# A change to a kernel

A Trainium2 kernel in Tile for eight cores. Each change is traced through the code before it is run; then its result is given, and at the end why.

## The inputs

From the reference program:

~~~python
D_MODEL = 2048
BATCH = 1
SEQ = 256
DEPTH = 1
EPS = 1e-6
SSM_D_INNER = 2 * D_MODEL
SSM_HEAD_DIM = 64
SSM_N_HEADS = SSM_D_INNER // SSM_HEAD_DIM
SSM_N_GROUPS = 8
SSM_HEADS_PER_GROUP = SSM_N_HEADS // SSM_N_GROUPS
SSM_D_STATE = 128
SSM_CONV = 4
SSM_CHUNK = 128
SSM_CONV_DIM = SSM_D_INNER + 2 * SSM_N_GROUPS * SSM_D_STATE
SSM_PROJ = SSM_D_INNER + SSM_CONV_DIM + SSM_N_HEADS
GDN_N_HEADS = 16
GDN_HEAD_K = 128
GDN_HEAD_V = 256
GDN_KEY_DIM = GDN_N_HEADS * GDN_HEAD_K
GDN_VAL_DIM = GDN_N_HEADS * GDN_HEAD_V
GDN_CONV = 4
GDN_CHUNK = 64
GDN_CONV_DIM = 2 * GDN_KEY_DIM + GDN_VAL_DIM
GDN_PROJ = GDN_CONV_DIM + GDN_VAL_DIM + 2 * GDN_N_HEADS
N_BRANCHES = 2
GATE_PROJ = N_BRANCHES * D_MODEL
IN_PROJ = SSM_PROJ + GDN_PROJ + GATE_PROJ
PEER_HEADS = 8
PEER_N_KEYS = 128
PEER_N_EXPERTS = PEER_N_KEYS * PEER_N_KEYS
PEER_D_KEY = 256
PEER_HALF = PEER_D_KEY // 2
PEER_TOPK = 16
PEER_TOKEN_BLOCK = 128
kernel_name = "hybrid_ssd_gdn_peer_block"
~~~

The reference program's inputs, by name, type and shape, before any split over the cores:

~~~text
x: bfloat16 [1, 256, 2048]
mix_norm_w: bfloat16 [1, 2048]
w_in: bfloat16 [1, 2048, 26720]
gate_b: bfloat16 [1, 2, 2048]
ssm_conv_w: bfloat16 [1, 4, 6144]
ssm_conv_b: bfloat16 [1, 6144]
ssm_dt_bias: bfloat16 [1, 64]
ssm_a_log: bfloat16 [1, 64]
ssm_d: bfloat16 [1, 64]
ssm_norm_w: bfloat16 [1, 4096]
gdn_conv_w: bfloat16 [1, 4, 8192]
gdn_dt_bias: bfloat16 [1, 16]
gdn_a_log: bfloat16 [1, 16]
gdn_norm_w: bfloat16 [1, 256]
w_branch_ssm: bfloat16 [1, 4096, 2048]
w_branch_gdn: bfloat16 [1, 4096, 2048]
w_out: bfloat16 [1, 2048, 2048]
ffn_norm_w: bfloat16 [1, 2048]
peer_w_q: bfloat16 [1, 2048, 2048]
peer_sub_keys: bfloat16 [1, 8, 2, 128, 128]
peer_u: bfloat16 [1, 16384, 2048]
peer_v: bfloat16 [1, 16384, 2048]
final_norm_w: bfloat16 [2048]
~~~

## The kernel

This version passes the check below. Parts that the changes do not touch are left out, as marked.

~~~python
from concourse import mybir
import concourse.bass as bass
from concourse.masks import make_identity
from concourse.kernels.custom_comms.mesh import (
    tile_mesh_allgather_device,
    tile_mesh_alltoall_device,
)
ACT = mybir.ActivationFunctionType
ALU = mybir.AluOpType
AX = mybir.AxisListType
F32 = mybir.dt.float32
BF16 = mybir.dt.bfloat16
I32 = mybir.dt.int32
U32 = mybir.dt.uint32
GRP = [list(range(8))]
EPS = 1e-6
GB = 10304
def input_shard_spec():
    c8 = ("core_a", "core_b", "hbm")
    return {
        "w_branch_ssm": (None, None, c8),
        "w_branch_gdn": (None, None, c8),
# ... lines 23 to 35 left out
DBG = None
def kernel(tc, ins, outs):
    nc = tc.nc
    V, S, G, T, SY = nc.vector, nc.scalar, nc.gpsimd, nc.tensor, nc.sync
    out = outs[0]
    pid = nc.partition_id()
    pid_s = pid
    def dump(name, ap, shape, dt=F32):
        if DBG is not None:
            d = nc.dram_tensor("dbg_" + name, list(shape), dt)
            G.dma_start(out=d[tuple(slice(None) for _ in shape)], in_=ap)
            DBG.append("dbg_" + name)
    from contextlib import ExitStack
    with ExitStack() as es:
        cst = es.enter_context(tc.tile_pool(name="cst", bufs=1))
        wp = es.enter_context(tc.tile_pool(name="wp", bufs=1))
        ur = es.enter_context(tc.tile_pool(name="ur", bufs=2))
        mid_es = ExitStack()
        mid = mid_es.enter_context(tc.tile_pool(name="mid", bufs=1))
        wk = mid_es.enter_context(tc.tile_pool(name="wk", bufs=2))
        ps = es.enter_context(tc.psum_pool(name="ps", bufs=3))
        ps2 = es.enter_context(tc.psum_pool(name="ps2", bufs=2))
        def rsqrt(x, shape):
            a = wk.tile(list(shape), F32, name="rq_a", tag="rqa", bufs=4)
            b = wk.tile(list(shape), F32, name="rq_b", tag="rqb", bufs=4)
            ai = a[:].bitcast(I32)
            V.tensor_scalar(ai, x.bitcast(I32), 1, None, ALU.logical_shift_right)
            V.tensor_scalar(ai, ai, -1.0, float(0x5F3759DF), ALU.mult, ALU.add)
            for it in range(2):
                V.scalar_tensor_tensor(b[:], a[:], -0.5, a[:], ALU.mult, ALU.mult)
                V.tensor_tensor(b[:], b[:], x, ALU.mult)
                V.scalar_tensor_tensor(x if it == 1 else a[:], b[:], 1.5, a[:], ALU.add, ALU.mult)
        def acc():
            return ps.tile([128, 512], F32, name="acc", tag="acc")
        def ch():
            return ps.tile([128, 512], F32, name="ch", tag="ch")
        def tpb(dt=BF16):
            return ps2.tile([128, 8, 128], dt, name="tpb", tag="tpb")
        def W16(name, slot):
            return wp.tile([128, 8192], BF16, name=name, tag=f"s{slot}")
        xst = W16("xst", 6)
        xs = xst[:, 0:4096].rearrange("p (a b) -> p a b", a=2)
        xn = xst[:, 4096:8192].rearrange("p (a b) -> p a b", a=2)
        xv = ins["x"][0].rearrange("(tt p) d -> p tt d", p=128)
        for tt in range(2):
            SY.dma_start(out=xs[:, tt, :], in_=xv[:, tt, :])
        cw = ur.tile([4, 2048], BF16, name="cw", tag="u")
        gcw = ins["gdn_conv_w"][0]
        scw = ins["ssm_conv_w"][0]
        scb = ins["ssm_conv_b"]
        mwr = wk.tile([32, 128], BF16, name="mwr", bufs=1)
        S.dma_start(out=mwr[0:16, :], in_=ins["mix_norm_w"][0].rearrange("(a b) -> a b", a=16))
        for (src, base, w, o) in ((gcw, 0, 256, 0), (gcw, 2048, 256, 256), (gcw, 4096, 512, 512),
                                  (scw, 0, 512, 1024), (scw, 4096, 128, 1536), (scw, 5120, 128, 1664)):
            S.dma_start(out=cw[0:4, o:o + w], in_=src[:, bass.ds(pid_s * w + base, w)])
        win = ins["w_in"][0].rearrange("(ko p) n -> p ko n", p=128)
        wsm = cst.tile([128, 16, 12], BF16, name="wsm")
        SY.dma_start(out=wsm[:, :, 0:8], in_=win[:, :, bass.ds(pid * 8 + 10240, 8)])
        SY.dma_start(out=wsm[:, :, 8:10], in_=win[:, :, bass.ds(pid * 2 + GB + 12304, 2)])
        SY.dma_start(out=wsm[:, :, 10:12], in_=win[:, :, bass.ds(pid * 2 + GB + 12288, 2)])
        sb12 = cst.tile([128, 12], BF16, name="sb12")
        V.memset(sb12[:], 0.0)
        al10 = cst.tile([128, 10], BF16, name="al10")
        SY.dma_start(out=sb12[:, 0:8], in_=ins["ssm_dt_bias"][0].partition_broadcast(128))
        SY.dma_start(out=sb12[:, 8:10], in_=ins["gdn_dt_bias"][0].partition_broadcast(128))
        SY.dma_start(out=al10[:, 0:8], in_=ins["ssm_a_log"][0].partition_broadcast(128))
        SY.dma_start(out=al10[:, 8:10], in_=ins["gdn_a_log"][0].partition_broadcast(128))
        def load_w(cols, t):
            n = sum(w for _, _, w in cols)
            tv = t[:, 0:16 * n].rearrange("p (ko n) -> p ko n", ko=16)
            o = 0
            for base, mul, w in cols:
                for kh in range(2):
                    SY.dma_start(out=tv[:, kh * 8:kh * 8 + 8, o:o + w],
                                 in_=win[:, kh * 8:kh * 8 + 8, bass.ds(pid * mul + base, w)])
                o += w
            return tv
        w_qk = load_w([(GB, 256, 256), (GB + 2048, 256, 256)], W16("w_qk", 0))
        brow = mid.tile([1, 768], BF16, name="brow")
        for (base, w, o) in ((0, 512, 0), (4096, 128, 512), (5120, 128, 640)):
            G.dma_start(out=brow[0:1, o:o + w], in_=scb[:, bass.ds(pid * w + base, w)])
        gnw = cst.tile([128, 256], BF16, name="gnw")
        SY.dma_start(out=gnw[:], in_=ins["gdn_norm_w"][0].partition_broadcast(128))
        itm = ur.tile([128, 1024], I32, name="itm", tag="u")
        iv = itm[:].rearrange("p (a b) -> p a b", a=8)
        skr = iv[:, 7, :].bitcast(BF16).rearrange("p (a b) -> p a b", a=2)
        SY.dma_start(out=skr, in_=ins["peer_sub_keys"][0, 0].rearrange("p k d -> k p d"))
        gbr = cw[0:2, 1792:2048]
        SY.dma_start(out=gbr, in_=ins["gate_b"][0])
        w_x = load_w([(4096, 512, 512)], W16("w_x", 2))
        bct = W16("bct", 3)
        w_bc = load_w([(8192, 128, 128), (9216, 128, 128)], bct)
        w_v = load_w([(GB + 4096, 512, 512)], W16("w_v", 1))
        dsk = cst.tile([128, 8], BF16, name="dsk")
        SY.dma_start(out=dsk[:], in_=ins["ssm_d"][0].partition_broadcast(128))
        snw = cst.tile([128, 512], BF16, name="snw")
        SY.dma_start(out=snw[:], in_=ins["ssm_norm_w"][0].partition_broadcast(128))
        w_zs = load_w([(0, 512, 512)], W16("w_zs", 4))
        w_zg = load_w([(GB + 8192, 512, 512)], W16("w_zg", 5))
        w_gt = load_w([(22624, 256, 256), (24672, 256, 256)], W16("w_gt", 6))
        ident = cst.tile([128, 128], BF16, name="ident")
        make_identity(nc, ident[:])
        onesf = cst.tile([128, 128], F32, name="onesf")
        V.memset(onesf[:], 1.0)
        onesb = cst.tile([1, 256], BF16, name="onesb")
        V.memset(onesb[:], 1.0)
        tri = cst.tile([128, 128], F32, name="tri")
        G.affine_select(tri[:], onesf[:], pattern=[[1, 128]], compare_op=ALU.is_ge, fill=0.0, base=0, channel_multiplier=-1)
        maskU = cst.tile([128, 128], BF16, name="maskU")
        V.memset(maskU[:], 0.0)
        G.affine_select(maskU[:], maskU[:], pattern=[[1, 128]], compare_op=ALU.is_ge, fill=-30000.0, base=0, channel_multiplier=-1)
        ii, jj, xr = iv[:, 0, :], iv[:, 1, :], iv[:, 2, :]
        G.iota(ii, pattern=[[1, 128]], base=0, channel_multiplier=0)
        G.iota(jj, pattern=[[0, 128]], base=0, channel_multiplier=1)
        iob = cst.tile([128, 128], BF16, name="iob")
        V.tensor_copy(iob[:], ii)
        iof16 = cst.tile([128, 16], F32, name="iof16")
        V.tensor_copy(iof16[:], ii[:, 0:16])
        mixT = cst.tile([128, 16], F32, name="mixT")
        pt = tpb()
        T.transpose(pt[:, 0, 0:16], mwr[0:16, :], ident[0:16, 0:16])
        V.tensor_copy(mixT[:], pt[:, 0, 0:16])
        xnT = bct[:, 4096:8192].rearrange("p (a b) -> p a b", a=16)
        ss = cst.tile([128, 2], F32, name="ss")
        ss2 = cst.tile([128, 2, 2], F32, name="ss2")
        for tt in range(2):
            S.activation(xn[:, tt, 0:1024], xs[:, tt, 0:1024], ACT.Square, accum_out=ss2[:, tt, 0:1])
            V.scalar_tensor_tensor(xn[:, tt, 1024:2048], xs[:, tt, 1024:2048], 1.0, xs[:, tt, 1024:2048], ALU.mult, ALU.mult, accum_out=ss2[:, tt, 1:2])
            V.tensor_tensor(ss[:, tt:tt + 1], ss2[:, tt, 0:1], ss2[:, tt, 1:2], ALU.add)
            V.tensor_scalar(ss[:, tt:tt + 1], ss[:, tt:tt + 1], 1.0 / 2048, EPS, ALU.mult, ALU.add)
            rsqrt(ss[:, tt:tt + 1], [128, 1])
            V.tensor_scalar(xn[:, tt, :], xs[:, tt, :], ss[:, tt:tt + 1], None, ALU.mult)
            for hf in range(2):
                pt = tpb()
                for k in range(8):
                    ko = hf * 8 + k
                    T.transpose(pt[:, k, :], xn[:, tt, ko * 128:(ko + 1) * 128], ident[:])
                if hf == 0 or tt == 0:
                    V.tensor_tensor(xnT[:, hf * 8:hf * 8 + 8, tt * 128:(tt + 1) * 128], pt[:],
                                    mixT[:, hf * 8:hf * 8 + 8].unsqueeze(2).to_broadcast([128, 8, 128]), ALU.mult)
                else:
                    for k in range(8):
                        ko = hf * 8 + k
                        S.mul(xnT[:, ko, tt * 128:(tt + 1) * 128], pt[:, k, :], mixT[:, ko:ko + 1])
        negA = cst.tile([128, 10], F32, name="negA")
        S.activation(negA[:], al10[:], ACT.Exp)
        V.tensor_scalar(negA[:], negA[:], -1.0, None, ALU.mult)
        pss = ch()
        for tt in range(2):
            for ko in range(16):
                T.matmul(pss[:, tt * 12:tt * 12 + 12], xnT[:, ko, tt * 128:(tt + 1) * 128], wsm[:, ko, :], start=ko == 0, stop=ko == 15)
        sm = cst.tile([128, 2, 12], F32, name="sm")
        V.tensor_tensor(sm[:], pss[:, 0:24].rearrange("p (a b) -> p a b", a=2), sb12[:].unsqueeze(1).to_broadcast([128, 2, 12]), ALU.add)
        sp = cst.tile([128, 2, 10], F32, name="sp")
        S.activation(sp[:], sm[:, :, 0:10], ACT.Softplus)
        beta = cst.tile([128, 2, 2], F32, name="beta")
        S.activation(beta[:], sm[:, :, 10:12], ACT.Tanh, scale=0.5)
        V.tensor_scalar(beta[:], beta[:], 0.5, 0.5, ALU.mult, ALU.add)
        dta = cst.tile([128, 2, 10], F32, name="dta")
        V.tensor_tensor(dta[:], sp[:], negA[:].unsqueeze(1).to_broadcast([128, 2, 10]), ALU.mult)
        pcs = ch()
        for tt in range(2):
            T.matmul(pcs[:, tt * 20:tt * 20 + 10], tri[:], dta[:, tt, :], start=True, stop=True)
            T.matmul(pcs[:, tt * 20 + 10:tt * 20 + 20], onesf[:], dta[:, tt, :], start=True, stop=True)
        cs = cst.tile([128, 2, 20], F32, name="cs")
        V.tensor_copy(cs[:], pcs[:, 0:40].rearrange("p (a b) -> p a b", a=2))
        ecs = cst.tile([128, 2, 10], F32, name="ecs")
        S.activation(ecs[:], cs[:, :, 0:10], ACT.Exp)
        tend = cst.tile([128, 2, 10], F32, name="tend")
        V.tensor_tensor(tend[:], cs[:, :, 10:20], cs[:, :, 0:10], ALU.subtract)
        S.activation(tend[:], tend[:], ACT.Exp)
        def decay(tt, h0, n, d):
            R = ch()
            Rv = R[:, 0:n * 128].rearrange("p (a b) -> p a b", a=n)
            T.matmul(Rv, ident[:], maskU[:].unsqueeze(1).to_broadcast([128, n, 128]), start=True, stop=False)
            for i in range(n):
                T.matmul(Rv[:, i, :], dta[:, tt, h0 + i:h0 + i + 1].to_broadcast([128, 128]), tri[:], start=False, stop=i == n - 1)
            df = wk.tile([128, 4, 128], F32, name="df", tag="f2k", bufs=2)
            V.tensor_tensor(df[:, 0:n, :], Rv, cs[:, tt, h0:h0 + n].unsqueeze(2).to_broadcast([128, n, 128]), ALU.subtract)
            S.activation(d, df[:, 0:n, :], ACT.Exp)
        dec = mid.tile([128, 2, 10, 128], BF16, name="dec")
        for tt in range(2):
            decay(tt, 8, 2, dec[:, tt, 8:10, :])
        cwT = cst.tile([128, 14, 4], F32, name="cwT")
        dgt = W16("diag", 7)
        diag = dgt[:, 0:14 * 4 * 128].rearrange("p (j k c) -> p j k c", j=14, k=4)
        pt = tpb()
        for j in range(14):
            T.transpose(pt[:, 0, j * 4:j * 4 + 4], cw[:, j * 128:(j + 1) * 128], ident[0:4, 0:4])
        V.tensor_copy(cwT[:], pt[:, 0, 0:56].rearrange("p (j k) -> p j k", j=14))
        for j in range(14):
            for k in range(4):
                (V if j < 8 else G).tensor_scalar(diag[:, j, k, :], ident[:], cwT[:, j, k:k + 1], None, ALU.mult)
        Mk = mid.tile([128, 7, 128], BF16, name="Mk")
        V.tensor_tensor(xr, ii, jj, ALU.bitwise_xor)
        for k in range(7):
            sh = iv[:, 3 + k % 4, :]
            V.tensor_scalar(sh, xr, k, None, ALU.logical_shift_right)
            V.tensor_scalar(Mk[:, k, :], sh, 1, None, ALU.is_equal)
        gb = cst.tile([128, 2, 2], F32, name="gb")
        pt = tpb()
        for ct in range(2):
            T.transpose(pt[:, ct, 0:2], gbr[:, ct * 128:(ct + 1) * 128], ident[0:2, 0:2])
            V.tensor_scalar(gb[:, :, ct], pt[:, ct, 0:2], 0.5, None, ALU.mult)
        skT = cst.tile([128, 2, 128], F32, name="skT")
        pt = tpb()
        for p in range(2):
            T.transpose(pt[:, p, :], skr[:, p, :], ident[:])
        V.tensor_copy(skT[:], pt[:, 0:2, :])
        pT = mid.tile([128, 14, 260], BF16, name="pT")
        G.memset(pT[:, :, 0:3], 0.0)
        ev = [0]
        def evac(o, i):
            ev[0] += 1
            if ev[0] % 2:
                V.tensor_copy(o, i)
            else:
                S.copy(o, i)
        def projT(w, wo, j):
            a = acc()
            for ko in range(16):
                T.matmul(a[:, 0:256], w[:, ko, wo:wo + 128], xnT[:, ko, :], start=ko == 0, stop=ko == 15)
            evac(pT[:, j, 3:259], a[:, 0:256])
        def projN(w, tt):
            a = acc()
            for ko in range(16):
                T.matmul(a[:], xnT[:, ko, tt * 128:(tt + 1) * 128], w[:, ko, :], start=ko == 0, stop=ko == 15)
            return a
        def convN(js, tt, dst, bias):
            a = acc()
            for n, j in enumerate(js):
                sl = a[:, n * 128:(n + 1) * 128]
                for k in range(4):
                    T.matmul(sl, pT[:, j, tt * 128 + k:tt * 128 + k + 128], diag[:, j, k, :], start=k == 0, stop=(k == 3 and not bias))
                if bias:
                    T.matmul(sl, onesb[0:1, 0:128], brow[0:1, (j - 8) * 128:(j - 7) * 128], start=False, stop=True)
            S.activation(dst, a[:, 0:len(js) * 128], ACT.Silu)
        def convT(j, dst):
            a = acc()
            for k in range(4):
                T.matmul(a[:, 0:256], diag[:, j, k, :], pT[:, j, k:k + 256], start=k == 0, stop=False)
            T.matmul(a[:, 0:256], brow[0:1, (j - 8) * 128:(j - 7) * 128], onesb[0:1, :], start=False, stop=True)
            S.activation(dst, a[:, 0:256], ACT.Silu)
        qk = mid.tile([128, 2, 512], BF16, name="qk")
        vv = mid.tile([128, 2, 512], BF16, name="vv")
        xx = mid.tile([128, 2, 512], BF16, name="xx")
        Bn = mid.tile([128, 128], BF16, name="Bn")
        BT = mid.tile([128, 256], BF16, name="BT")
        CT = mid.tile([128, 256], BF16, name="CT")
        for j in range(4):
            projT(w_qk, j * 128, j)
        for tt in range(2):
            for h0 in (0, 4):
                decay(tt, h0, 4, dec[:, tt, h0:h0 + 4, :])
        for tt in range(2):
            convN([0, 1, 2, 3], tt, qk[:, tt, :], False)
        LT = mid.tile([128, 4, 128], BF16, name="LT")
        AT = mid.tile([128, 4, 128], BF16, name="AT")
        kdec = mid.tile([128, 2, 128], BF16, name="kdec")
        gq = mid.tile([128, 2, 2, 128], BF16, name="gq")
        rqk = cst.tile([128, 2, 4], F32, name="rqk")
        rkb = cst.tile([128, 2, 2], F32, name="rkb")
        rkbg = cst.tile([128, 2, 2], F32, name="rkbg")
        rqg = cst.tile([128, 2, 2], F32, name="rqg")
        rke = cst.tile([128, 2, 2], F32, name="rke")
        for tt in range(2):
            sq = wk.tile([128, 512], F32, name="sq", tag="f2k", bufs=2)
# ... lines 303 to 313 left out
            for h in range(2):
                q_ = qk[:, tt, h * 128:(h + 1) * 128]
                k_ = qk[:, tt, 256 + h * 128:256 + (h + 1) * 128]
                nn = wk.tile([128, 5, 128], BF16, name="nn")
# ... lines 318 to 330 left out
                nT = wk.tile([128, 3, 128], BF16, name="nT")
# ... lines 332 to 340 left out
        for tt in range(2):
            L2 = LT[:, tt * 2:tt * 2 + 2, :]
            X = wk.tile([128, 2, 128], BF16, name=f"X{tt}")
            XT = wk.tile([128, 2, 128], BF16, name=f"XT{tt}")
            for k in range(7):
                ck = wk.tile([128, 2, 128], BF16, name=f"ck{tt}", bufs=2)
# ... lines 347 to 357 left out
                P1 = wk.tile([128, 2, 128], BF16, name=f"P1{tt}", tag=f"P1{tt}", bufs=2)
# ... lines 359 to 364 left out
                if k < 6:
                    for i in range(2):
                        T.matmul(z3[:, i, :], XT[:, i, :], P1[:, i, :], start=True, stop=True)
                    Xn = wk.tile([128, 2, 128], BF16, name=f"X{tt}")
                    V.tensor_tensor(Xn[:], X[:], z3, ALU.add)
                XTn = wk.tile([128, 2, 128], BF16, name=f"XT{tt}")
                V.tensor_tensor(XTn[:], XT[:], z2, ALU.add)
                XT = XTn
                if k < 6:
                    X = Xn
            XTs.append(XT)
        yT = cst.tile([128, 2, 2, 4, 128], BF16, name="yT")
# ... lines 377 to 380 left out
        def finish_y(y, br, tt):
            pt = tpb()
            for j in range(4):
                T.transpose(pt[:, j, :], y[:, j * 128:(j + 1) * 128], ident[:])
            V.tensor_copy(yT[:, br, tt, :, :], pt[:, 0:4, :])
            tile_mesh_allgather_device(tc, yflat[br][:, tt], yT[:, br, tt, :, :].rearrange("p a b -> p (a b)"),
                                       "R p f -> S p R f", replica_groups=GRP)
# ... lines 388 to 394 left out
        for tt in range(2):
            convN([8, 9, 10, 11], tt, xx[:, tt, :], True)
        h0 = mid.tile([128, 512], BF16, name="h0")
        ysum = []
        for tt in range(2):
            pcb = ch()
            T.matmul(pcb[:, 0:128], BT[:, tt * 128:(tt + 1) * 128], CT[:, tt * 128:(tt + 1) * 128], start=True, stop=True)
            cb = wk.tile([128, 128], BF16, name="cb")
            V.tensor_copy(cb[:], pcb[:, 0:128])
            x3 = xx[:, tt, :].rearrange("p (a b) -> p a b", a=8)
            xdt = wk.tile([128, 8, 64], BF16, name="xdt", tag="b1k", bufs=4)
            V.tensor_tensor(xdt[:], x3, sp[:, tt, 0:8].unsqueeze(2).to_broadcast([128, 8, 64]), ALU.mult)
            py = ch()
            for q in range(2):
                sc = wk.tile([128, 4, 128], BF16, name="sc", tag="b1k", bufs=4)
# ... lines 410 to 413 left out
            y1 = wk.tile([128, 512], F32, name="y1", tag="y1", bufs=2)
            V.tensor_tensor(y1[:].rearrange("p (a b) -> p a b", a=8), x3, dsk[:].unsqueeze(2).to_broadcast([128, 8, 64]), ALU.mult)
            V.tensor_tensor(y1[:], y1[:], py[:], ALU.add)
            if tt == 0:
                xde = wk.tile([128, 8, 64], BF16, name="xde", tag="b1k", bufs=4)
# ... lines 419 to 422 left out
            else:
                p_f = ch()
                T.matmul(p_f[:], CT[:, 128:256], h0[:], start=True, stop=True)
                yo = wk.tile([128, 512], F32, name="sq", tag="f2k", bufs=2)
# ... lines 427 to 433 left out
        for tt in range(2):
# ... lines 435 to 437 left out
        vn = mid.tile([128, 2, 512], BF16, name="vn")
        S1 = mid.tile([128, 2, 256], BF16, name="S1")
        osum = pT[:].rearrange("p a b -> p (a b)")[:, 0:2048].bitcast(F32).rearrange("p (a b) -> p a b", a=2)
        for tt in range(2):
            rhs = vb[:, 0, :]
            if tt == 1:
# ... lines 444 to 446 left out
                r = wk.tile([128, 512], BF16, name="r", tag="b1k", bufs=4)
# ... lines 448 to 464 left out
            oss = wk.tile([128, 2], F32, name="oss")
            for h in range(2):
                jk = wk.tile([128, 512], BF16, name="jk", tag="b1k", bufs=4)
# ... lines 468 to 472 left out
        for tt in range(2):
            a = projN(w_zs, tt)
            wz = wk.tile([128, 512], BF16, name="wz", tag="b1k", bufs=4)
# ... lines 476 to 478 left out
            oss = wk.tile([128, 2], F32, name="oss")
            jk = wk.tile([128, 512], BF16, name="jk", tag="b1k", bufs=4)
# ... lines 481 to 483 left out
            y = wk.tile([128, 512], BF16, name="y", tag="b1k", bufs=4)
            V.scalar_tensor_tensor(y[:], y1[:], oss[:, 0:1], snw[:], ALU.mult, ALU.mult)
            finish_y(y, 0, tt)
        for tt in range(2):
            a = projN(w_zg, tt)
            wz = wk.tile([128, 512], BF16, name="wz", tag="b1k", bufs=4)
            S.activation(wz[:], a[:], ACT.Silu)
            y = wk.tile([128, 512], BF16, name="y", tag="b1k", bufs=4)
# ... lines 492 to 495 left out
        def stage_ur(i):
            t = ur.tile([128, 2048], BF16, name="u", tag="u")
            SY.dma_start(out=t[:], in_=uv[i])
            urow[i] = t[:]
        def stage4(i0, slot):
            tv = W16(f"ust{i0}", slot)[:].rearrange("p (a d) -> p a d", a=4)
            for k in range(4):
                SY.dma_start(out=tv[:, k, :], in_=uv[i0 + k])
                urow[i0 + k] = tv[:, k, :]
        def load_b(nm, slot):
            tv = W16(nm, slot)[:].rearrange("p (k n) -> p k n", k=32)
            src = ins[nm][0].rearrange("(k p) n -> p k n", p=128)
            for q in range(2):
                SY.dma_start(out=tv[:, q * 16:q * 16 + 16, :], in_=src[:, q * 16:q * 16 + 16, :])
            return tv
# ... lines 511 to 516 left out
        xres = cst.tile([128, 512], BF16, name="xres")
        wff = cst.tile([128, 512], BF16, name="wff")
        fwB = cst.tile([128, 512], BF16, name="fwB")
# ... lines 520 to 526 left out
        selz = cst.tile([128, 240], BF16, name="selz")
        V.memset(selz[:], 0.0)
        m32 = cst.tile([128, 128], F32, name="m32")
        with nc.allow_low_precision(reason="0/1 sums"):
            V.tensor_reduce(selz[:, 112:128], ident[:].rearrange("p (r c) -> p c r", r=8), AX.X, ALU.add)
            tm32 = wk.tile([128, 32], F32, name="tm32", bufs=1)
            V.tensor_reduce(tm32[:], ident[:].rearrange("p (r c) -> p c r", r=4), AX.X, ALU.add)
        V.tensor_scalar(m32[:].rearrange("p (r c) -> p r c", r=4), tm32[:].unsqueeze(1).to_broadcast([128, 4, 32]), 1.0 / 2048, None, ALU.mult)
        gT = cst.tile([128, 2, 2, 256], BF16, name="gT")
        mid_es.close()
        l8 = es.enter_context(tc.tile_pool(name="l8", bufs=1, reuse_waits="tile"))
        wk = es.enter_context(tc.tile_pool(name="wk2", bufs=2, reuse_waits="tile"))
        def A8(name, slot, shape, dt=BF16):
            return l8.tile(shape, dt, name=name, tag=f"l{slot}")
        ET = mybir.EngineType
        es.enter_context(tc.manual_schedule(engines={ET.PE, ET.DVE, ET.Activation, ET.SP}))
        for g in range(2):
            for ct in range(2):
                a = acc()
                for ko in range(16):
                    T.matmul(a[:, 0:256], w_gt[:, ko, g * 256 + ct * 128:g * 256 + ct * 128 + 128], xnT[:, ko, :], start=ko == 0, stop=ko == 15)
                S.activation(gT[:, g, ct, :], a[:, 0:256], ACT.Tanh, bias=gb[:, g, ct:ct + 1], scale=0.5)
            V.tensor_scalar(gT[:, g, :, :], gT[:, g, :, :], 0.5, 0.5, ALU.mult, ALU.add)
        wo = A8("wo", 2, [128, 2, 2048])
        SY.dma_start(out=wo[:], in_=ins["w_out"][0].rearrange("(c p) n -> p c n", p=128))
        wq = A8("wq", 3, [128, 16, 256])
        SY.dma_start(out=wq[:], in_=ins["peer_w_q"][0].rearrange("(k p) n -> p k n", p=128))
        UT = [None] * 4
        UTSLOT = (3, 6, 7, 4)
        def utr(i):
            q = i // 4
            if UT[q] is None:
                UT[q] = W16(f"UT{q}", UTSLOT[q])[:].rearrange("p (k e) -> p k e", k=16)
            for hf in range(2):
                pt = ps.tile([128, 8, 128], BF16, name="ut", tag="acc")
                for k in range(8):
                    ko = hf * 8 + k
                    T.transpose(pt[:, k, :], urow[i][:, ko * 128:(ko + 1) * 128], ident[:])
                evac(UT[q][:, hf * 8:hf * 8 + 8, (i % 4) * 128:(i % 4 + 1) * 128], pt[:])
        tm = wk.tile([128, 2, 256], F32, name="tm", tag="t2k", bufs=3)
        for ct in range(2):
            a = ch()
# ... lines 569 to 572 left out
        mix = wk.tile([128, 2, 256], BF16, name="mix", bufs=1)
        pw = A8("pw", 0, [128, 2, 2048])
        red2 = A8("red2", 1, [128, 2, 2048])
        for tt in range(2):
            sl = slice(tt * 128, (tt + 1) * 128)
            for ct in range(2):
                a = ch()
                for k in range(32):
                    T.matmul(a[:, 0:128], wbg[:, k, ct * 128:(ct + 1) * 128], yall[1][:, tt, k // 4, k % 4, :], start=k == 0, stop=k == 31)
                t = wk.tile([128, 128], F32, name="tms")
# ... lines 583 to 591 left out
        for i in range(2):
            utr(i)
        stage_ur(14)
        stage_ur(15)
        for i in range(2, 6):
            utr(i)
        ph = ch()
        T.matmul(ph[:], ident[:], xres[:], start=True, stop=False)
        for tt in range(2):
            for b in range(4):
                s = b * 32 + tt * 16
                T.matmul(ph[:], selz[:, 112 - s:240 - s], red2[:, tt, b * 512:(b + 1) * 512], start=False, stop=tt == 1 and b == 3)
        hs1 = wk.tile([128, 1], F32, name="hs1", bufs=1)
        hjk = wk.tile([128, 512], BF16, name="hjk", tag="jk1", bufs=1)
        S.activation(hjk[:], ph[:], ACT.Square, accum_out=hs1[:])
        def tok_rs(s):
            p_ = ch()
            T.matmul(p_[:, 0:1], m32[:], s[:], start=True, stop=True)
            V.tensor_scalar(s[:], p_[:, 0:1], EPS, None, ALU.add)
            rsqrt(s[:], [128, 1])
        tok_rs(hs1)
        hnr = wk.tile([128, 512], BF16, name="hnr", tag="r1", bufs=1)
        V.scalar_tensor_tensor(hnr[:], ph[:], hs1[:], wff[:], ALU.mult, ALU.mult)
        utr(6)
        utr(7)
        hhl = wk.tile([128, 2, 512], BF16, name="hhl", bufs=1)
        hnl = wk.tile([128, 512], BF16, name="hnl", bufs=1)
        pt = tpb()
        for j in range(4):
            T.transpose(pt[:, j, :], hnr[:, j * 128:(j + 1) * 128], ident[:])
        V.tensor_copy(hnl[:], pt[:, 0:4, :].rearrange("p a b -> p (a b)"))
        hnT = A8("hnT", 2, [128, 8, 512])
        tile_mesh_allgather_device(tc, hnT[:], hnl[:], "R p f -> S p R f", replica_groups=GRP)
        S.copy(hhl[:, 0, :], ph[:])
        V.tensor_tensor(hhl[:, 1, :], ph[:], hhl[:, 0, :], ALU.subtract)
        hv = hnT[:].rearrange("p r (j b t) -> p r j b t", j=4, b=4)
        for i in range(8, 13):
            utr(i)
        def hn(ko):
            return hv[:, :, ko % 4, ko // 4, :]
        def v3(a):
            return a.rearrange("p (r t) -> p r t", r=8)
        qT = wk.tile([128, 2, 256], F32, name="qT", tag="t2k", bufs=3)
        for p in range(2):
            a = ch()
            for ko in range(16):
                T.matmul(v3(a[:, 0:256]), wq[:, ko, p * 128:(p + 1) * 128], hn(ko), start=ko == 0, stop=ko == 15)
            S.copy(qT[:, p, :].rearrange("p (u r t) -> p r u t", u=2, r=8), a[:, 0:256].rearrange("p (r u t) -> p r u t", r=8, u=2))
        gall = A8("gall", 3, [128, 2, 128, 16])
        gin = A8("gin", 1, [128, 2, 8, 256])
        coef = A8("coef", 0, [128, 16, 256])
        def umm(i):
            a = acc()
            for ko in range(16):
                T.matmul(v3(a[:, 0:256]), UT[i // 4][:, ko, (i % 4) * 128:(i % 4 + 1) * 128], hn(ko), start=ko == 0, stop=ko == 15)
            S.activation(coef[:, i, :].rearrange("p (u r t) -> p r u t", u=2, r=8), a[:, 0:256].rearrange("p (r u t) -> p r u t", r=8, u=2), ACT.Gelu)
        vt = []
        vsrc = ins["peer_v"][0].rearrange("(i p) d -> p i d", p=128)
        VSLOT = (5, 2, 0, 1)
        def vload(p):
            q, h = divmod(p, 2)
            if h == 0:
                vt.append(W16(f"V{q}", VSLOT[q])[:].rearrange("p (i d) -> p i d", i=4))
            tv = vt[q]
            SY.dma_start(out=tv[:, h * 2:h * 2 + 2, :], in_=vsrc[:, q * 4 + h * 2:q * 4 + h * 2 + 2, :])
        def scores(tt):
            psc = ch()
            for p in range(2):
                T.matmul(psc[:, p * 128:(p + 1) * 128], qT[:, p, tt * 128:(tt + 1) * 128], skT[:, p, :], start=True, stop=True)
            sc = wk.tile([128, 2, 128], F32, name="sc2", tag="t1k", bufs=4)
            S.copy(sc[:], psc[:, 0:256].rearrange("p (a b) -> p a b", a=2))
            return sc
        def top16(vals, v, ix, n):
            V.max(v[:, 0:8], vals)
            V.max_index(ix[:, 0:8], v[:, 0:8], vals)
            c2 = wk.tile([128, 256], F32, name="c2", tag="t1k", bufs=4)
            V.match_replace(c2[:, 0:n], v[:, 0:8], vals, -3e38)
            V.max(v[:, 8:16], c2[:, 0:n])
            V.max_index(ix[:, 8:16], v[:, 8:16], c2[:, 0:n])
        def route(tt, sc):
            v16 = wk.tile([128, 2, 16], F32, name="v16")
            i16 = wk.tile([128, 2, 16], U32, name="i16")
            for p in range(2):
                top16(sc[:, p, :], v16[:, p, :], i16[:, p, :], 128)
            i16f = wk.tile([128, 2, 16], F32, name="i16f")
            V.tensor_copy(i16f[:], i16[:])
            cand = wk.tile([128, 16, 16], F32, name="cand", tag="t1k", bufs=4)
            V.tensor_tensor(cand[:], v16[:, 0, :].unsqueeze(2).to_broadcast([128, 16, 16]),
                            v16[:, 1, :].unsqueeze(1).to_broadcast([128, 16, 16]), ALU.add)
            tv_ = wk.tile([128, 16], F32, name="tv")
            ti_ = wk.tile([128, 16], U32, name="ti")
            top16(cand[:].rearrange("p a b -> p (a b)"), tv_[:], ti_[:], 256)
            info = wk.tile([128, 3, 16], BF16, name="info")
            gx = wk.tile([128, 16], F32, name="gx")
            gs = wk.tile([128, 1], F32, name="gs")
            V.tensor_scalar(gs[:], tv_[:, 0:1], -1.0, None, ALU.mult)
            S.activation(gx[:], tv_[:], ACT.Exp, bias=gs[:])
            ab = wk.tile([128, 2, 16], U32, name="ab")
            V.tensor_scalar(ab[:, 0, :], ti_[:], 4, None, ALU.logical_shift_right)
            V.tensor_scalar(ab[:, 1, :], ti_[:], 15, None, ALU.bitwise_and)
            abf = wk.tile([128, 2, 16], F32, name="abf")
            V.tensor_copy(abf[:], ab[:])
            for w in range(2):
                oh = wk.tile([128, 16, 16], F32, name="oh", tag="t1k", bufs=4)
                V.tensor_tensor(oh[:], abf[:, w, :].unsqueeze(2).to_broadcast([128, 16, 16]),
                                iof16[:].unsqueeze(1).to_broadcast([128, 16, 16]), ALU.is_equal)
                V.tensor_tensor(oh[:], oh[:], i16f[:, w, :].unsqueeze(1).to_broadcast([128, 16, 16]), ALU.mult)
                with nc.allow_low_precision(reason="indices up to 127 are exact in bf16"):
                    V.tensor_reduce(info[:, w, :], oh[:], AX.X, ALU.add)
            gs2 = wk.tile([128, 1], F32, name="gs2")
            V.tensor_reduce(gs2[:], gx[:], AX.X, ALU.add)
            V.reciprocal(gs2[:], gs2[:])
            V.tensor_scalar(info[:, 2, :], gx[:], gs2[:], None, ALU.mult)
            return info
        slots = {}
        def send_info(tt, info):
            pt = tpb()
            for w in range(3):
                T.transpose(pt[0:16, w, :], info[:, w, :], ident[:])
            i48 = wk.tile([16, 3, 128], BF16, name="i48")
            V.tensor_copy(i48[:], pt[0:16, 0:3, :])
            slot = wk.tile([128, 3, 16], BF16, name="slot")
            tile_mesh_alltoall_device(tc, slot[:], i48[:], "R k v (S t) -> S (R k) v t", replica_groups=GRP)
            slots[tt] = slot
        def slf_of(tt):
            slf = wk.tile([128, 3, 16], F32, name="slf")
            V.tensor_copy(slf[:], slots[tt][:])
            return slf
        def gates(tt, slf, t4):
            pg = ch()
            for t in range(4):
                tk = t4 * 4 + t
                A_ = wk.tile([128, 128], BF16, name="A_", bufs=4)
                B_ = wk.tile([128, 128], BF16, name="B_", bufs=4)
                V.tensor_scalar(A_[:], iob[:], slf[:, 0, tk:tk + 1], slf[:, 2, tk:tk + 1], ALU.is_equal, ALU.mult)
                V.tensor_scalar(B_[:], iob[:], slf[:, 1, tk:tk + 1], None, ALU.is_equal)
                T.matmul(pg[:, t * 128:(t + 1) * 128], B_[:], A_[:], start=True, stop=True)
            S.copy(gall[:, tt, :, t4 * 4:t4 * 4 + 4].rearrange("p i t -> p t i"), pg[:].rearrange("p (t i) -> p t i", t=4))
        def send_gates(tt):
            tile_mesh_alltoall_device(tc, gin[:, tt], gall[:, tt].rearrange("p (s i) t -> p s (i t)", s=8), "R p S f -> S p R f", replica_groups=GRP)
        def gate_coef(tt, i):
            c3 = coef[:, i, tt * 128:(tt + 1) * 128].rearrange("p (r t) -> p r t", r=8)
            V.tensor_tensor(c3, c3, gin[:, tt].rearrange("p r (i t) -> p r i t", i=16)[:, :, i, :], ALU.mult)
        sc0 = scores(0)
        sc1 = scores(1)
        vload(0)
        umm(0)
        info0 = route(0, sc0)
        umm(1)
        umm(2)
        umm(3)
        send_info(0, info0)
        umm(4)
        utr(13)
        info1 = route(1, sc1)
        umm(5)
        utr(14)
        umm(6)
        utr(15)
        send_info(1, info1)
        umm(7)
        slf0 = slf_of(0)
        umm(8)
        gates(0, slf0, 0)
        gates(0, slf0, 1)
        umm(9)
        gates(0, slf0, 2)
        umm(10)
        gates(0, slf0, 3)
        send_gates(0)
        for p in range(1, 8):
            vload(p)
        slf1 = slf_of(1)
        umm(11)
        gates(1, slf1, 0)
        umm(12)
        gates(1, slf1, 1)
        umm(13)
        gates(1, slf1, 2)
        umm(14)
        gates(1, slf1, 3)
        send_gates(1)
        umm(15)
        for tt in range(2):
            for i in range(16):
                gate_coef(tt, i)
        part = W16("part", 3)[:, 0:4096].rearrange("p (a b) -> p a b", a=2)
        red = A8("red", 2, [128, 2, 2048])
        for tt in range(2):
            for b in range(4):
                a = acc()
                for i in range(16):
                    T.matmul(a[:], coef[:, i, tt * 128:(tt + 1) * 128], vt[i // 4][:, i % 4, b * 512:(b + 1) * 512],
                             start=i == 0, stop=i == 15)
                evac(part[:, tt, b * 512:(b + 1) * 512], a[:])
                if b % 2:
                    sl = slice((b - 1) * 512, (b + 1) * 512)
                    tile_mesh_alltoall_device(tc, red[:, tt, sl], part[:, tt, sl], "R (S t) d -> S (R t) d", replica_groups=GRP)
        pf = ch()
        for k in range(2):
            T.matmul(pf[:], ident[:], hhl[:, k, :], start=k == 0, stop=False)
        for tt in range(2):
            for b in range(4):
                s = b * 32 + tt * 16
                T.matmul(pf[:], selz[:, 112 - s:240 - s], red[:, tt, b * 512:(b + 1) * 512], start=False, stop=tt == 1 and b == 3)
        fss = cst.tile([128, 1], F32, name="fss")
        fjk = wk.tile([128, 512], BF16, name="fjk", tag="jk1", bufs=1)
        S.activation(fjk[:], pf[:], ACT.Square, accum_out=fss[:])
        tok_rs(fss)
        fo = wk.tile([128, 512], BF16, name="fo", tag="r1", bufs=1)
        V.scalar_tensor_tensor(fo[:], pf[:], fss[:], fwB[:], ALU.mult, ALU.mult)
        fall = A8("fall", 3, [128, 8, 512])
        tile_mesh_allgather_device(tc, fall[:], fo[:], "R p f -> S p R f", replica_groups=GRP)
        ov = out[0].rearrange("(u r t) d -> u t r d", u=2, r=8)
        for b in range(4):
            for u in range(2):
                p0 = b * 32 + u * 16
                (SY if u else S).dma_start(out=ov[u][:, :, b * 512:(b + 1) * 512], in_=fall[p0:p0 + 16, :, :])
~~~

## The check

Each version is built for the chip and then run in the instruction-level simulator with its race detector on. The run must end, and the outputs must be finite and agree with the reference within bounds. A version can fail by a data race, a semaphore race, a deadlock, NaN or inf, wrong values, a read of memory that it has not written, or a refusal by the build. The simulator fills memory that was never written with NaN and refuses most reads of bytes that still belong to an earlier tile. Tile gives a tile its slot at its first write; tiles of one tag take their slots in the order in which the code first writes them, while other ready work may be reordered; a deadlock over slots is found when the kernel is built. The race detector takes semaphore waits and drains, with what follows from them, as order. Queue order serves between TensorE's matmuls and transposes, except in the row-tile case below; on another engine it does not order a compute instruction's write after an earlier compute instruction's read, whatever the distance. It also counts as data races, when nothing orders them, two engines on one PSUM bank and 32-partition quadrant, reads included; two matmuls from different row tiles of one tiling mode into one bank and quadrant; and two Pool instructions in which different Q7 cores both read or both write the same 16 partitions, the cores being counted from each operand's start partition. A wait on an engine's compute instruction covers its earlier compute instructions. Most reads of SBUF or PSUM bytes last written under another tensor's name are refused, padding included.

## Change 1, to the kernel above

~~~diff
--- before.py
+++ after.py
@@ -65,6 +65,12 @@
                 V.scalar_tensor_tensor(b[:], a[:], -0.5, a[:], ALU.mult, ALU.mult)
                 V.tensor_tensor(b[:], b[:], x, ALU.mult)
                 V.scalar_tensor_tensor(x if it == 1 else a[:], b[:], 1.5, a[:], ALU.add, ALU.mult)
+        epst = cst.tile([128, 1], F32, name="epst")
+        V.memset(epst[:], EPS)
+        S.preload_act_table(ACT.Sqrt)
+        def rsq1(x, src, scale):
+            S.activation(x, src, ACT.Sqrt, bias=epst[:], scale=scale)
+            V.reciprocal(x, x)
         def acc():
             return ps.tile([128, 512], F32, name="acc", tag="acc")
         def ch():
@@ -83,12 +89,25 @@
         gcw = ins["gdn_conv_w"][0]
         scw = ins["ssm_conv_w"][0]
         scb = ins["ssm_conv_b"]
-        mwr = wk.tile([32, 128], BF16, name="mwr", bufs=1)
-        S.dma_start(out=mwr[0:16, :], in_=ins["mix_norm_w"][0].rearrange("(a b) -> a b", a=16))
+        itm = ur.tile([128, 1024], I32, name="itm", tag="u")
+        iv = itm[:].rearrange("p (a b) -> p a b", a=8)
+        mwr = iv[0:16, 6, 0:64].bitcast(BF16)
+        S.dma_start(out=mwr, in_=ins["mix_norm_w"][0].rearrange("(a b) -> a b", a=16))
         for (src, base, w, o) in ((gcw, 0, 256, 0), (gcw, 2048, 256, 256), (gcw, 4096, 512, 512),
                                   (scw, 0, 512, 1024), (scw, 4096, 128, 1536), (scw, 5120, 128, 1664)):
             S.dma_start(out=cw[0:4, o:o + w], in_=src[:, bass.ds(pid_s * w + base, w)])
         win = ins["w_in"][0].rearrange("(ko p) n -> p ko n", p=128)
+        def load_w(cols, t):
+            n = sum(w for _, _, w in cols)
+            tv = t[:, 0:16 * n].rearrange("p (ko n) -> p ko n", ko=16)
+            o = 0
+            for base, mul, w in cols:
+                for kh in range(2):
+                    SY.dma_start(out=tv[:, kh * 8:kh * 8 + 8, o:o + w],
+                                 in_=win[:, kh * 8:kh * 8 + 8, bass.ds(pid * mul + base, w)])
+                o += w
+            return tv
+        w_qk = load_w([(GB, 256, 256), (GB + 2048, 256, 256)], W16("w_qk", 0))
         wsm = cst.tile([128, 16, 12], BF16, name="wsm")
         SY.dma_start(out=wsm[:, :, 0:8], in_=win[:, :, bass.ds(pid * 8 + 10240, 8)])
         SY.dma_start(out=wsm[:, :, 8:10], in_=win[:, :, bass.ds(pid * 2 + GB + 12304, 2)])
@@ -100,24 +119,11 @@
         SY.dma_start(out=sb12[:, 8:10], in_=ins["gdn_dt_bias"][0].partition_broadcast(128))
         SY.dma_start(out=al10[:, 0:8], in_=ins["ssm_a_log"][0].partition_broadcast(128))
         SY.dma_start(out=al10[:, 8:10], in_=ins["gdn_a_log"][0].partition_broadcast(128))
-        def load_w(cols, t):
-            n = sum(w for _, _, w in cols)
-            tv = t[:, 0:16 * n].rearrange("p (ko n) -> p ko n", ko=16)
-            o = 0
-            for base, mul, w in cols:
-                for kh in range(2):
-                    SY.dma_start(out=tv[:, kh * 8:kh * 8 + 8, o:o + w],
-                                 in_=win[:, kh * 8:kh * 8 + 8, bass.ds(pid * mul + base, w)])
-                o += w
-            return tv
-        w_qk = load_w([(GB, 256, 256), (GB + 2048, 256, 256)], W16("w_qk", 0))
         brow = mid.tile([1, 768], BF16, name="brow")
         for (base, w, o) in ((0, 512, 0), (4096, 128, 512), (5120, 128, 640)):
             G.dma_start(out=brow[0:1, o:o + w], in_=scb[:, bass.ds(pid * w + base, w)])
         gnw = cst.tile([128, 256], BF16, name="gnw")
         SY.dma_start(out=gnw[:], in_=ins["gdn_norm_w"][0].partition_broadcast(128))
-        itm = ur.tile([128, 1024], I32, name="itm", tag="u")
-        iv = itm[:].rearrange("p (a b) -> p a b", a=8)
         skr = iv[:, 7, :].bitcast(BF16).rearrange("p (a b) -> p a b", a=2)
         SY.dma_start(out=skr, in_=ins["peer_sub_keys"][0, 0].rearrange("p k d -> k p d"))
         gbr = cw[0:2, 1792:2048]
@@ -153,7 +159,7 @@
         V.tensor_copy(iof16[:], ii[:, 0:16])
         mixT = cst.tile([128, 16], F32, name="mixT")
         pt = tpb()
-        T.transpose(pt[:, 0, 0:16], mwr[0:16, :], ident[0:16, 0:16])
+        T.transpose(pt[:, 0, 0:16], mwr, ident[0:16, 0:16])
         V.tensor_copy(mixT[:], pt[:, 0, 0:16])
         xnT = bct[:, 4096:8192].rearrange("p (a b) -> p a b", a=16)
         ss = cst.tile([128, 2], F32, name="ss")
@@ -162,8 +168,7 @@
             S.activation(xn[:, tt, 0:1024], xs[:, tt, 0:1024], ACT.Square, accum_out=ss2[:, tt, 0:1])
             V.scalar_tensor_tensor(xn[:, tt, 1024:2048], xs[:, tt, 1024:2048], 1.0, xs[:, tt, 1024:2048], ALU.mult, ALU.mult, accum_out=ss2[:, tt, 1:2])
             V.tensor_tensor(ss[:, tt:tt + 1], ss2[:, tt, 0:1], ss2[:, tt, 1:2], ALU.add)
-            V.tensor_scalar(ss[:, tt:tt + 1], ss[:, tt:tt + 1], 1.0 / 2048, EPS, ALU.mult, ALU.add)
-            rsqrt(ss[:, tt:tt + 1], [128, 1])
+            rsq1(ss[:, tt:tt + 1], ss[:, tt:tt + 1], 1.0 / 2048)
             V.tensor_scalar(xn[:, tt, :], xs[:, tt, :], ss[:, tt:tt + 1], None, ALU.mult)
             for hf in range(2):
                 pt = tpb()
@@ -229,7 +234,7 @@
         Mk = mid.tile([128, 7, 128], BF16, name="Mk")
         V.tensor_tensor(xr, ii, jj, ALU.bitwise_xor)
         for k in range(7):
-            sh = iv[:, 3 + k % 4, :]
+            sh = iv[:, 3 + k % 3, :]
             V.tensor_scalar(sh, xr, k, None, ALU.logical_shift_right)
             V.tensor_scalar(Mk[:, k, :], sh, 1, None, ALU.is_equal)
         gb = cst.tile([128, 2, 2], F32, name="gb")
@@ -255,7 +260,7 @@
             a = acc()
             for ko in range(16):
                 T.matmul(a[:, 0:256], w[:, ko, wo:wo + 128], xnT[:, ko, :], start=ko == 0, stop=ko == 15)
-            evac(pT[:, j, 3:259], a[:, 0:256])
+            S.copy(pT[:, j, 3:259], a[:, 0:256])
         def projN(w, tt):
             a = acc()
             for ko in range(16):
@@ -547,13 +552,14 @@
                     T.matmul(a[:, 0:256], w_gt[:, ko, g * 256 + ct * 128:g * 256 + ct * 128 + 128], xnT[:, ko, :], start=ko == 0, stop=ko == 15)
                 S.activation(gT[:, g, ct, :], a[:, 0:256], ACT.Tanh, bias=gb[:, g, ct:ct + 1], scale=0.5)
             V.tensor_scalar(gT[:, g, :, :], gT[:, g, :, :], 0.5, 0.5, ALU.mult, ALU.add)
+        S.preload_act_table(ACT.Sqrt)
         wo = A8("wo", 2, [128, 2, 2048])
         SY.dma_start(out=wo[:], in_=ins["w_out"][0].rearrange("(c p) n -> p c n", p=128))
         wq = A8("wq", 3, [128, 16, 256])
         SY.dma_start(out=wq[:], in_=ins["peer_w_q"][0].rearrange("(k p) n -> p k n", p=128))
         UT = [None] * 4
         UTSLOT = (3, 6, 7, 4)
-        def utr(i):
+        def utr(i, both=None):
             q = i // 4
             if UT[q] is None:
                 UT[q] = W16(f"UT{q}", UTSLOT[q])[:].rearrange("p (k e) -> p k e", k=16)
@@ -562,7 +568,7 @@
                 for k in range(8):
                     ko = hf * 8 + k
                     T.transpose(pt[:, k, :], urow[i][:, ko * 128:(ko + 1) * 128], ident[:])
-                evac(UT[q][:, hf * 8:hf * 8 + 8, (i % 4) * 128:(i % 4 + 1) * 128], pt[:])
+                (both or (V.tensor_copy if hf == 0 else S.copy))(UT[q][:, hf * 8:hf * 8 + 8, (i % 4) * 128:(i % 4 + 1) * 128], pt[:])
         tm = wk.tile([128, 2, 256], F32, name="tm", tag="t2k", bufs=3)
         for ct in range(2):
             a = ch()
@@ -607,8 +613,7 @@
         def tok_rs(s):
             p_ = ch()
             T.matmul(p_[:, 0:1], m32[:], s[:], start=True, stop=True)
-            V.tensor_scalar(s[:], p_[:, 0:1], EPS, None, ALU.add)
-            rsqrt(s[:], [128, 1])
+            rsq1(s[:], p_[:, 0:1], 1.0)
         tok_rs(hs1)
         hnr = wk.tile([128, 512], BF16, name="hnr", tag="r1", bufs=1)
         V.scalar_tensor_tensor(hnr[:], ph[:], hs1[:], wff[:], ALU.mult, ALU.mult)
@@ -647,12 +652,14 @@
             S.activation(coef[:, i, :].rearrange("p (u r t) -> p r u t", u=2, r=8), a[:, 0:256].rearrange("p (r u t) -> p r u t", r=8, u=2), ACT.Gelu)
         vt = []
         vsrc = ins["peer_v"][0].rearrange("(i p) d -> p i d", p=128)
-        VSLOT = (5, 2, 0, 1)
-        def vload(p):
+        VSLOT = (2, 0, 1, 5)
+        def vload(p, gate=None):
             q, h = divmod(p, 2)
             if h == 0:
                 vt.append(W16(f"V{q}", VSLOT[q])[:].rearrange("p (i d) -> p i d", i=4))
             tv = vt[q]
+            if gate is not None:
+                S.copy(tv[0:1, h * 2, 0:1], gate)
             SY.dma_start(out=tv[:, h * 2:h * 2 + 2, :], in_=vsrc[:, q * 4 + h * 2:q * 4 + h * 2 + 2, :])
         def scores(tt):
             psc = ch()
@@ -735,75 +742,104 @@
         sc0 = scores(0)
         sc1 = scores(1)
         vload(0)
+        def vg(p, i):
+            vload(p, coef[0:1, i, 0:1])
+        info0 = route(0, sc0)
         umm(0)
-        info0 = route(0, sc0)
+        vg(1, 0)
         umm(1)
+        utr(13, S.copy)
         umm(2)
+        vg(2, 2)
         umm(3)
+        utr(14, S.copy)
+        umm(4)
         send_info(0, info0)
-        umm(4)
-        utr(13)
-        info1 = route(1, sc1)
+        vg(3, 4)
         umm(5)
-        utr(14)
+        utr(15, S.copy)
+        vg(4, 5)
+        slf0 = slf_of(0)
         umm(6)
-        utr(15)
-        send_info(1, info1)
+        gates(0, slf0, 0)
         umm(7)
-        slf0 = slf_of(0)
+        vg(5, 7)
+        gates(0, slf0, 1)
+        gates(0, slf0, 2)
         umm(8)
-        gates(0, slf0, 0)
-        gates(0, slf0, 1)
-        umm(9)
-        gates(0, slf0, 2)
-        umm(10)
         gates(0, slf0, 3)
         send_gates(0)
-        for p in range(1, 8):
-            vload(p)
+        info1 = route(1, sc1)
+        vg(6, 8)
+        umm(9)
+        umm(10)
+        vg(7, 10)
+        umm(11)
+        umm(12)
+        send_info(1, info1)
+        umm(13)
         slf1 = slf_of(1)
-        umm(11)
+        for i in range(14):
+            gate_coef(0, i)
+        umm(14)
         gates(1, slf1, 0)
-        umm(12)
         gates(1, slf1, 1)
-        umm(13)
+        umm(15)
+        gate_coef(0, 14)
+        gate_coef(0, 15)
         gates(1, slf1, 2)
-        umm(14)
         gates(1, slf1, 3)
         send_gates(1)
-        umm(15)
-        for tt in range(2):
-            for i in range(16):
-                gate_coef(tt, i)
+        S.preload_act_table(ACT.Sqrt)
         part = W16("part", 3)[:, 0:4096].rearrange("p (a b) -> p a b", a=2)
         red = A8("red", 2, [128, 2, 2048])
-        for tt in range(2):
-            for b in range(4):
-                a = acc()
-                for i in range(16):
-                    T.matmul(a[:], coef[:, i, tt * 128:(tt + 1) * 128], vt[i // 4][:, i % 4, b * 512:(b + 1) * 512],
-                             start=i == 0, stop=i == 15)
-                evac(part[:, tt, b * 512:(b + 1) * 512], a[:])
-                if b % 2:
-                    sl = slice((b - 1) * 512, (b + 1) * 512)
-                    tile_mesh_alltoall_device(tc, red[:, tt, sl], part[:, tt, sl], "R (S t) d -> S (R t) d", replica_groups=GRP)
+        def vmm(tt, b):
+            a = acc()
+            for i in range(16):
+                T.matmul(a[:], coef[:, i, tt * 128:(tt + 1) * 128], vt[i // 4][:, i % 4, b * 512:(b + 1) * 512], start=i == 0, stop=i == 15)
+            evac(part[:, tt, b * 512:(b + 1) * 512], a[:])
+        def vsend(tt, b0, n):
+            sl = slice(b0 * 512, (b0 + n) * 512)
+            tile_mesh_alltoall_device(tc, red[:, tt, sl], part[:, tt, sl], "R (S t) d -> S (R t) d", replica_groups=GRP)
+        def vsel(tt, b, stop=False):
+            s = b * 32 + tt * 16
+            T.matmul(pf[:], selz[:, 112 - s:240 - s], red[:, tt, b * 512:(b + 1) * 512], start=False, stop=stop)
+        vmm(0, 0)
+        for i in range(16):
+            gate_coef(1, i)
+        vmm(0, 1)
+        vsend(0, 0, 2)
+        vmm(0, 2)
+        vmm(0, 3)
+        vsend(0, 2, 2)
+        vmm(1, 0)
         pf = ch()
         for k in range(2):
             T.matmul(pf[:], ident[:], hhl[:, k, :], start=k == 0, stop=False)
-        for tt in range(2):
-            for b in range(4):
-                s = b * 32 + tt * 16
-                T.matmul(pf[:], selz[:, 112 - s:240 - s], red[:, tt, b * 512:(b + 1) * 512], start=False, stop=tt == 1 and b == 3)
+        vmm(1, 1)
+        vsend(1, 0, 2)
+        for b in range(4):
+            vsel(0, b)
+        vmm(1, 2)
+        vsend(1, 2, 1)
+        vsel(1, 0)
+        vsel(1, 1)
+        vmm(1, 3)
+        vsend(1, 3, 1)
+        vsel(1, 2)
+        vsel(1, 3, True)
         fss = cst.tile([128, 1], F32, name="fss")
         fjk = wk.tile([128, 512], BF16, name="fjk", tag="jk1", bufs=1)
         S.activation(fjk[:], pf[:], ACT.Square, accum_out=fss[:])
         tok_rs(fss)
         fo = wk.tile([128, 512], BF16, name="fo", tag="r1", bufs=1)
-        V.scalar_tensor_tensor(fo[:], pf[:], fss[:], fwB[:], ALU.mult, ALU.mult)
-        fall = A8("fall", 3, [128, 8, 512])
-        tile_mesh_allgather_device(tc, fall[:], fo[:], "R p f -> S p R f", replica_groups=GRP)
-        ov = out[0].rearrange("(u r t) d -> u t r d", u=2, r=8)
-        for b in range(4):
-            for u in range(2):
-                p0 = b * 32 + u * 16
-                (SY if u else S).dma_start(out=ov[u][:, :, b * 512:(b + 1) * 512], in_=fall[p0:p0 + 16, :, :])
+        fall = A8("fall", 3, [128, 2, 8, 256])
+        ov = out[0].rearrange("(u r t) (b w c) -> u b w t r c", u=2, r=8, b=4, w=2)
+        for w in range(2):
+            cs_ = slice(w * 256, (w + 1) * 256)
+            V.scalar_tensor_tensor(fo[:, cs_], pf[:, cs_], fss[:], fwB[:, cs_], ALU.mult, ALU.mult)
+            tile_mesh_allgather_device(tc, fall[:, w], fo[:, cs_], "R p f -> S p R f", replica_groups=GRP, stream=f"out{w}")
+            for b in range(4):
+                for u in range(2):
+                    p0 = b * 32 + u * 16
+                    (SY if u else S).dma_start(out=ov[u, b, w], in_=fall[p0:p0 + 16, w, :, :])
~~~

### Trace

1. The hunks, in order.
 - `epst` [128,1] F32 joins `cst`; `rsq1` and a table preload are added.
 - `itm` (tag `u`) is created earlier; `mwr` becomes `iv[0:16, 6, 0:64]` as BF16. `load_w` and `w_qk` move ahead of `wsm`.
 - The transpose takes `mwr`; the x norm uses `rsq1`; `sh` uses `3 + k % 3`; `projT` evacuates with `S.copy`.
 - A second preload. `utr` picks its evacuation engine by `hf` or `both`. `tok_rs` uses `rsq1`.
 - `VSLOT` becomes (2,0,1,5); `vload` takes a gate copy into the V tile.
 - The umm/gates/vload sequence is reordered. `vmm`, `vsend`, `vsel` split the final loop, `pf` is opened earlier, and the last two sends of tt=1 carry 512 columns each.
 - `fall` becomes [128,2,8,256], with two gathers on streams `out0` and `out1`.

2. `rsq1`: is every operand legal and written? `V.memset(epst[:], EPS)` precedes all uses and `epst` stays in `cst`. ACT computes sqrt(scale*in+bias), which is sqrt(mean+eps) with scale 1/2048. `V.reciprocal(x, x)` finishes it, as the Trainium skill's ScalarE page advises in place of the Rsqrt function. In `tok_rs` the input is `p_[:, 0:1]` in PSUM, fp32, which ACT may read; `m32` already holds 1/2048, so scale 1.0 fits. That page reports 58 ULP measured for sqrt, small beside BF16 outputs.

3. `mwr`: 64 I32 columns give 128 BF16 columns, matching the [16,128] DMA. Does scratch overwrite it? `sh` for k=0..6 takes rows 3,4,5,3,4,5,3; `ii`, `jj`, `xr` are rows 0,1,2 and `skr` is row 7. Row 6 belongs to `mwr` alone. The transpose reads partitions 0:16 of `itm`, written under that name by the DMA.

4. Tag `u` has `bufs=2`. The first write of `itm` now comes before that of `cw`; each takes one of two slots, and the later `stage_ur` tiles wait on both tiles' last readers, all in the setup part. No third `u` tile stands in between, so nothing waits in a circle.

5. `utr` and `projT`: each `ut` [128,8,128] BF16 tile is 2048 bytes, one bank. VectorE or ScalarE reads it into SBUF after its eight transposes. Both engines may read PSUM, and each `ut` tile has one reader.

6. V slots. `vload(0)` takes s2 now, before `utr(13)`. Could s2 still hold row 13? The `stage4` calls are left out. The worst case can still be run: SP waits at `vload(0)` for the transposes of `utr(13)`, and ACT waits at the gate of `vg(1, 0)`. PE order is umm(0), umm(1), ut hf0, ut hf1, which need acc slots a, b, c, a. Slot a is freed by Gelu 0, which stands before the `vg(1, 0)` copy on ACT. The transposes therefore finish without ACT passing the gate, and no cycle forms.

7. V1 is first written at `vg(2, 2)`, after `utr(13)`'s evacuation in ACT order. V2 at `vg(4, 5)` and V3 at `vg(6, 8)` follow `utr(15)`, the last reader of any staged row. The branch weights are consumed before `ph`. These slots can be freed by work already behind them.

8. Gate copies. `S.copy(tv[0:1, h * 2, 0:1], gate)` for p=1 writes column block 2 of V0 and reads `coef[0:1, 0, 0:1]`, written by Gelu in umm(0). For p=4 it reads coef 5 after umm(5); for p=7 it reads coef 10 after umm(10). The DMA behind it covers the same element, a write after write that Tile tracks, so the garbage element is replaced before any `vmm`. `gate_coef(0, i)` later rewrites coef on DVE; that write follows a tracked ACT read.

9. Count of umm: 0 to 15 appear once each. Rows 13, 14, 15 are transposed before umm(2), umm(4) and umm(6), and first used at umm(13). UT3 is complete in time.

10. `gate_coef`: tt=0, i=0..13 runs after umm(13); 14 and 15 run after umm(15). All sixteen stand before `vmm(0, 0)`. For tt=1 the loop stands after `vmm(0, 0)`, which reads only columns 0:128 of each coef row, and before `vmm(1, 0)`. No matmul sees an ungated half. `gin[:, 0]` is sent before the first of these and `gin[:, 1]` before the second set.

11. Does the long life of `sc1` starve `t1k` (4 slots)? In `route(0)`, `sc0`, `sc1`, c2, c2 fill four. `cand` then takes `sc0`'s slot or a finished c2's, because the readers of both in the two `top16` calls precede it; the next c2 and two `oh` tiles take slots that finished tiles leave. `sc1` already lived through `route(0)` before the change. Nothing else uses `t1k` before `route(1)`. `slf`, `slot` and `i48` have two buffers and two uses; `pg` takes one `ch` bank at a time.

12. `part` in s3 follows UT0, last read by umm(3). `red` in l2 follows hnT, last read by umm(15), which stands before `vmm(0, 0)`. `fall` in l3 follows gall, last read by `send_gates(1)`. Each new tile waits on work earlier in the order.

13. `pf` group: one ch bank, `start` on the first ident matmul only, then hhl 1, vsel(0,0..3), vsel(1,0..3), stop on the last. That is ten matmuls, all eight (tt,b) pairs present. The interleaved `vmm` groups lie in acc banks, so their starts clear other banks: the Trainium skill's PSUM page limits the clear to the bank written. Each vsel reads a `red` range that an earlier vsend fills: (0,0,2), (0,2,2), (1,0,2), (1,2,1), (1,3,1) cover 4+4 blocks.

14. Can PE wait on a send that needs PE later? vsel(0,·) follows vsends 0 and 2, both before it; vsel(1,0) follows `vsend(1, 0, 2)`; vsel(1,2) and vsel(1,3) follow the last sends. All cores run the same order, so each peer reaches its send before its wait.

15. The output. `fo[:, 0:256]` is written and gathered, then `fo[:, 256:512]`, disjoint. `fall[:, w]` is [128,8,256], matching p R f. The column of `ov[u, b, w]` is b*512 + w*256 + c and the row u*128 + r*16 + t, as before; shapes are [16,8,256] on both sides. The insides of `stream=` and of `preload_act_table` are not printed; the printed lines give no conflict.

16. Space: `epst` adds 4 bytes of data per partition, `mwr` leaves wk, `fall` keeps 4096 columns. Growth is negligible.

17. Weighing: no step yields a fault. The riskiest new access is the ACT gate write into V0 while SP may still wait for s2. It closes because Gelu 0 stands before `vg(1, 0)` on ACT, leaving PE enough acc slots, and because the following `SY.dma_start` rewrites the element. What remains is unseen slot assignment and stream handling. The version is expected to pass.

Verdict before the run: it passes the check (chance of passing: 77 in 100).

### Result

The version passed the check.

## Why change 1 passed

A near version deadlocked:

~~~text
concourse.bass_interp.DeadlockException: Deadlock detected!
Tile ut_2669 (needed by I-2670, InstMatmult from kernel.py::570) is waiting for a slot of tag 'acc' of pool 'ps' (bufs=3); all of that tag's slots are held by acc_2621, acc_2639, ut_2659.
Tile V3_2618 (needed by I-2619, InstTensorCopy from kernel.py::662) is waiting for a slot of tag 's5' of pool 'wp' (bufs=1); all of that tag's slots are held by ust10_1878.
Tile fall_3146 (needed by I-3150, InstRemoteDMABroadcastHostgenTriggerAnt from custom_comms/mesh.py::135) is waiting for a slot of tag 'l3' of pool 'l8' (bufs=1); all of that tag's slots are held by gall_2224.
[cut]
~~~

From that version to this one:

~~~diff
--- before.py
+++ after.py
@@ -749,11 +749,14 @@
         vg(1, 0)
         umm(1)
+        utr(13, S.copy)
         umm(2)
         vg(2, 2)
         umm(3)
+        utr(14, S.copy)
         umm(4)
         send_info(0, info0)
         vg(3, 4)
         umm(5)
+        utr(15, S.copy)
         vg(4, 5)
         slf0 = slf_of(0)
@@ -772,8 +775,5 @@
         umm(10)
         vg(7, 10)
-        utr(13, S.copy)
-        utr(14, S.copy)
         umm(11)
-        utr(15, S.copy)
         umm(12)
         send_info(1, info1)
~~~

The delicate place is V3, not V0. The message puts `ust10` in `s5`, and `stage4(i0, slot)` gives it rows 10 to 13, so `utr(13, S.copy)` is its last reader. With `VSLOT = (2, 0, 1, 5)`, V3 needs that slot too, first written by the ACT gate copy in `vg(6, 8)`.

In the near version `utr(13, S.copy)` comes after `vg(7, 10)`. ACT stops at V3's copy (I-2619). PE goes on. Counting numbers on from I-2619 in the order of the code (a tile, 16 matmuls and a Gelu for each umm; then the copy and DMA of `vg(7, 10)`; then a tile, eight transposes and a copy for each half row), acc_2621 and acc_2639 are umm(9) and umm(10), and ut_2659 is the first half of row 13. Their emptying, two Gelu and one `S.copy`, stands behind the V3 copy on ACT. ut_2669, the second half, gets no `acc` slot, so `ust10` is never released. The `fall` line is downstream.

Here `utr(13, S.copy)` follows `umm(1)`; its transposes and evacuations precede `vg(6, 8)` on PE and ACT, so the circle cannot close. The deciding rule comes from the code (one V3 slot, three `acc` slots, ACT listed in `tc.manual_schedule`); the message confirms it.

The trace in hindsight. The forecast was right. Step 7 decided it: "V3 at `vg(6, 8)` follow `utr(15)`, the last reader of any staged row". False in step 17: "The riskiest new access is the ACT gate write into V0"; the near version's block was V3 in `s5`. Step 6 tested row 13 in `s2`; the message places rows 10 to 13 in `s5`, so that worst case did not arise, though its count of `acc` slots holds. Steps 6 and 7 rested on left-out `stage4` and `load_b` calls. In step 11, that `cand` "takes `sc0`'s slot" is a guess. Step 2 misquotes the ScalarE page: it advises the reciprocal first and then the `Sqrt`, while `rsq1` takes the `Sqrt` first; the value is the same in exact arithmetic. The result settles the doubt over slot assignment at the build, and those over `stream=` and `preload_act_table` for the simulator only; the chip is not run.

To carry over. When a gate copy on an engine listed in `tc.manual_schedule` makes the first write of a reused single slot, check that the old tile's last reader, and every PSUM evacuation it needs from that engine, comes earlier in the code.
